# A change to a kernel

A Trainium2 kernel in raw Bass. Each change is traced through the code before it is run; then its result is given, and at the end why.

## The inputs

From the reference program:

~~~python
D_MODEL = 1024
BATCH = 1
SEQ = 512
DEPTH = 1
HEAD_DIM = 64
D_ATTN = D_MODEL // 2
D_RWKV = D_MODEL - D_ATTN
N_Q_HEADS = D_ATTN // HEAD_DIM
N_KV_HEADS = max(1, N_Q_HEADS // 4)
Q_PER_KV = N_Q_HEADS // N_KV_HEADS
D_KV = N_KV_HEADS * HEAD_DIM
WINDOW = 128
BLOCK = 128
N_BUCKETS = 32
MAX_DISTANCE = 128
N_RWKV_HEADS = D_RWKV // HEAD_DIM
LORA_DECAY = 64
LORA_ICLR = 64
LORA_GATE = 128
RWKV_COLS = 3 * D_RWKV + LORA_DECAY + LORA_ICLR + LORA_GATE
RWKV_SPLITS = (D_RWKV, 2 * D_RWKV, 3 * D_RWKV, 3 * D_RWKV + LORA_DECAY, 3 * D_RWKV + LORA_DECAY + LORA_ICLR)
D_IN = D_ATTN + 2 * D_KV + RWKV_COLS
D_FF = 4 * D_MODEL
CONV_WIDTH = 3
NORM_EPS = 1e-6
GN_EPS = 64e-5
NEG_INF = -1e30
DEPTH_2 = 2
ROT_DIM = HEAD_DIM // 4
ROPE_THETA = 500000.0
Q_BLOCK = 128
EPS = 1e-6
FOX_HEADS = D_MODEL // (2 * HEAD_DIM)
FOX_WIDTH = FOX_HEADS * HEAD_DIM
FOX_FGATE_BIAS = 3.0
DIFF_V_DIM = 2 * HEAD_DIM
DIFF_HEADS = D_MODEL // (2 * DIFF_V_DIM)
DSA_NOPE = HEAD_DIM - ROT_DIM
def setup_inputs(seed=0):
    out = dict(first_inputs(seed))
    for name, value in second_inputs(seed + 1).items():
        if name != "x":
            out[name + "_2"] = value
    return out
def setup_inputs(seed=0):
    import zlib
    import numpy as np
    out = dict(_drawn_inputs(seed))
    spreads = {}
    factors = {'norm_mix_post': 2.691,
     'norm_ffn_pre': 2.943,
     'norm_ffn_post': 3.988,
     'sinks': 4.297,
     'ln_x_g': 3.039,
     'attn_norm_2': 3.798,
     'ffn_norm_2': 4.288,
     'final_norm_2': 2.848,
     'ev_fgate_b_2': 5.496,
     'ev_lambda_q1_2': 3.653,
     'ev_lambda_k1_2': 2.684,
     'ev_subln_2': 7.25,
     'od_kv_norm_2': 8.0,
     'ffn_conv_b_2': 4.213}
    for name, (base, spread) in spreads.items():
        noise = np.random.default_rng([zlib.crc32(name.encode()), seed]).standard_normal(out[name].shape)
        drawn = base * np.exp(spread * noise) if base else spread * noise
        out[name] = __import__('jax').numpy.asarray(drawn.astype(out[name].dtype))
    for name, factor in factors.items():
        out[name] = (out[name] * factor).astype(out[name].dtype)
    return out
~~~

## The kernel

This version passes the check below. Parts that the changes do not touch are left out, as marked.

~~~python
from contextlib import ExitStack, contextmanager
import math
import numpy as np
import concourse.bass as bass
from concourse import mybir
ALU = mybir.AluOpType
ACT = mybir.ActivationFunctionType
AX = mybir.AxisListType
F32 = mybir.dt.float32
F32R = mybir.dt.float32r
P = 128
D = 1024
KD = D // P
# ... lines 14 to 16 left out
NH = 8
# ... lines 18 to 29 left out
CST = {}
# ... lines 31 to 44 left out
def constants():
    c = np.zeros((P, CST_W), np.float32)
    def put(name, a):
        lo, hi = CST[name]
# ... lines 49 to 102 left out
def _program(nc, a, out, whole):
    names = [0]
    def sb(ctx, name, shape, dt=F32, side=None):
# ... lines 106 to 129 left out
    bank = [banks[:, i, :] for i in range(8)]
    scratch = nc.dram_tensor("scratch", (NH, RLEN), F32, kind="Internal").ap()
    forgets = nc.dram_tensor("forgets", (NH, S), F32, kind="Internal").ap()
    xT = sb(whole, "xT", [P, KD, S])
    cst = sb(whole, "cst", [P, 3 * P])
    ident, ones, pair = (cst[:, i * P:(i + 1) * P] for i in range(3))
# ... lines 136 to 143 left out
        feed["hi"], feed["lo"] = (sb(feed["scope"], n, [P, KD, S], F32R, "right") for n in ("xhi", "xlo"))
# ... lines 145 to 148 left out
    at = 0
# ... lines 150 to 165 left out
    RAW, CUT, AHEAD = 2, 4, 2
# ... lines 167 to 171 left out
    w_hi, w_lo, w_used = (sig(n, True) for n in ("w_hi", "w_lo", "w_used"))
# ... lines 173 to 234 left out
    def three_passes(pe, acc, b, n, hi, lo, first, last, ready=None):
        for k in range(n):
            if ready:
                pe.wait_ge(ready.h, k + 1)
            pe.matmul(acc, whi[b][:, k, :], hi(k), start=first and k == 0, stop=False)
            pe.matmul(acc, whi[b][:, k, :], lo(k), start=False, stop=False)
            mm = pe.matmul(acc, wlo[b][:, k, :], hi(k), start=False, stop=last and k == n - 1)
        return mm
    act_chain, dve_chain = sig("act_chain", True), sig("dve_chain", True)
    def cst_dma(sp, dst, name, signal, rows_=P):
        lo, hi = CST[name]
        sp.dma_start(dst, a["cst"][0:rows_, lo:hi]).then_inc(signal.h, 16)
    class Tables:
# ... lines 248 to 256 left out
        def sp(self, sp):
            sp.dma_start(self.pi, a["positions_2"][0:1, :].broadcast_to([P, S])).then_inc(self.got.h, 16)
# ... lines 259 to 280 left out
    def setup():
        with ExitStack() as ctx:
# ... lines 283 to 285 left out
            hi, lo, acc = feed["hi"], feed["lo"], feed["acc"]
# ... lines 287 to 301 left out
            def _(pe):
                pe.wait_ge(s_p.h, 16 * len(rows_of))
                pe.wait_ge(s_x.h, 32)
                pe.transpose(bank[7][:, 0:NROW], prow[0:NROW, :], ident[0:NROW, 0:NROW]).then_inc(packed.h, 1)
# ... lines 306 to 312 left out
            def _(dve):
                dve.wait_ge(packed.h, 1)
                dve.tensor_copy(pcol[:, :], bank[7][:, 0:NROW]).then_inc(taken.h, 1)
                for k in range(KD + 1):
                    if k < KD:
                        dve.wait_ge(turned.h, k + 1)
                        dve.tensor_copy(xT[:, k, :], bank[k][:, :]).then_inc(taken.h, 1)
# ... lines 320 to 330 left out
            def _(act):
                for k in range(KD):
                    act.wait_ge(taken.h, k + 2)
                    act.activation(hi[:, k, :], xT[:, k, :], ACT.Identity, scale=col("norm_mix_pre", k)).then_inc(uppered.h, 1)
                    if k >= 3:
                        act.wait_ge(summed.h, k - 2)
                    act.activation(sq[:, k % 2, :] if k else acc, xT[:, k, :], ACT.Square).then_inc(squared.h, 1)
                for s in range(AHEAD):
                    split_hi(act, s)
    class Rstd:
        def __init__(self, ctx, n, width, eps, base):
            self.n, self.width, self.eps, self.base = n, width, eps, base
            self.st = sb(ctx, "st", [P, 3, NT * n])
# ... lines 344 to 358 left out
        def act(self, act):
            act.wait_ge(self.meaned.h, 1)
            act.activation(self.st[:, 1, :], self.st[:, 0, :], ACT.Sqrt).then_inc(self.rooted.h, 1)
        def dve(self, dve):
            dve.wait_ge(self.ready.h, 1)
            dve.tensor_scalar(self.st[:, 0, :], bank[self.base][:, 0:NT * self.n], 1.0 / self.width, self.eps, ALU.mult, ALU.add)\
               .then_inc(self.meaned.h, 1)
            dve.wait_ge(self.rooted.h, 1)
            dve.reciprocal(self.st[:, 2, :], self.st[:, 1, :]).then_inc(self.inverted.h, 1)
        def of(self, q=0):
            return bank[self.base - q][:, :]
    def norm(src, n, width, eps, finish, groups=1):
        with ExitStack() as ctx:
            sq = sb(ctx, "sq", [P, n, S])
            squared, added = sig("squared"), sig("added")
# ... lines 374 to 382 left out
            def _(pe):
                for q in range(groups):
                    if per > 1:
                        pe.wait_ge(added.h, (q + 1) * (per - 1))
# ... lines 387 to 392 left out
            def _(dve):
                chain = Chain(dve, dve_chain)
                for k in range(n):
                    if k % per:
                        x = sq[:, k - k % per, :]
                        dve.wait_ge(squared.h, k + 1)
                        dve.tensor_tensor(x, x, sq[:, k, :], ALU.add).then_inc(added.h, 1)
                        added.n += 1
                        dve.wait_ge(added.h, added.n)
# ... lines 402 to 405 left out
    class Ready:
        TILES, SUMS, SPREAD = 0, -1, 0
# ... lines 408 to 423 left out
    class Post:
        TILES, SUMS, SPREAD = 3, 3, 4
# ... lines 426 to 438 left out
        def act(self, act):
            self.first.act(act)
            for k in range(KD):
                act.wait_ge(self.moved.h, k + 1)
                act.activation(self.hi[:, k, :], xT[:, k, :], ACT.Identity, scale=col(self.scale[0], self.scale[1] + k)).then_inc(self.uppered.h, 1)
                act.activation(self.src[:, k, :], xT[:, k, :], ACT.Square).then_inc(self.squared.h, 1)
        def act_after(self, act):
            self.rs.act(act)
        def dve(self, dve):
# ... lines 448 to 450 left out
            for k in range(KD + 1):
# ... lines 452 to 458 left out
                if k < KD:
                    dve.wait_ge(self.scaled.h, k + 1)
                    dve.tensor_tensor(xT[:, k, :], self.y[k % 2], xT[:, k, :], ALU.add).then_inc(self.moved.h, 1)
# ... lines 462 to 469 left out
    class Cut:
        def __init__(self, src, hi, lo, n=KD):
            self.n = n
            self.src, self.hi, self.lo, self.uppered, self.ready, self.known = src, hi, lo, sig("uppered"), sig("ready"), None
        def act(self, act):
            for k in range(self.n):
                act.activation(self.hi[:, k, :], self.src[:, k, :], ACT.Copy).then_inc(self.uppered.h, 1)
        def dve(self, dve, chain):
            for k in range(self.n):
                dve.wait_ge(self.uppered.h, k + 1)
                dve.tensor_tensor(self.lo[:, k, :], self.src[:, k, :], self.hi[:, k, :].bitcast(F32), ALU.subtract).then_inc(self.ready.h, 1)
# ... lines 481 to 496 left out
        def __init__(self, ctx, cosT, sinT, banks_=(4, 5, 6)):
# ... lines 498 to 520 left out
    def in_turn(pe, s0, tiles_, hi, lo, ready):
        for k in range(KD):
            pe.wait_ge(ready.h, k + 1)
            for m in range(tiles_):
# ... lines 525 to 530 left out
                if k == KD - 1:
                    mm.then_inc(w_used.h, 1)
    def project(n, dst, lead=None, side=None, post=None, before=None):
        s0 = state["s"]
        hi, lo, rs = feed["hi"], feed["lo"], feed["rs"]
# ... lines 536 to 540 left out
        with ExitStack() as ctx:
# ... lines 542 to 559 left out
            def _(pe):
# ... lines 561 to 567 left out
                for m in range(n):
                    s = s0 + m
                    if m >= tiles_:
# ... lines 571 to 573 left out
                        three_passes(pe, bank[m % 4][:, :], s % CUT, KD, lambda k: hi[:, k, :], lambda k: lo[:, k, :], True, True)\
                            .then_inc(w_used.h, 1)
# ... lines 576 to 583 left out
            def _(act):
# ... lines 585 to 591 left out
                for m in range(n):
                    if m >= AHEAD or not lead:
                        split_hi(act, s0 + m + AHEAD)
                    act.wait_ge(w_used.h, s0 + m + 1)
# ... lines 596 to 612 left out
    def project_out(oT, scale, mixed=None, make_side=None, nk=KD):
        s0, n = state["s"], KD
        free, moved, uppered, squared, summed = (sig(x) for x in ("free", "moved", "uppered", "squared", "summed"))
        with ExitStack() as ctx:
            hi, lo = sb(ctx, "hi", [P, nk, S], F32R), sb(ctx, "lo", [P, nk, S], F32R)
# ... lines 618 to 631 left out
            def _(pe):
                for m in range(n):
# ... lines 634 to 637 left out
                    three_passes(pe, bank[m % 4][:, :], s % CUT, nk, lambda k: hi[:, k, :], lambda k: lo[:, k, :], True, True,
                                 lead.ready if m == 0 else None).then_inc(w_used.h, 1)
# ... lines 640 to 642 left out
            def _(act):
                lead.act(act)
                for m in range(n):
# ... lines 646 to 648 left out
                    to = sq[:, m % 2, :] if m else acc
                    if side:
                        side.act(act, m)
                    if mixed is not None:
                        act.wait_ge(lead.ready.h, KD)
                        act.wait_ge(w_used.h, s0 + m + 1)
                        act.activation(mixed[:, m, :], bank[m % 4][:, :], ACT.Copy)
                        act.activation(to, bank[m % 4][:, :], ACT.Square).then_inc(free.h, 1)
                    else:
                        act.wait_ge(free.h, m + 1)
                        act.activation(feed["hi"][:, m, :], xT[:, m, :], ACT.Identity, scale=col(scale[0], scale[1] + m)).then_inc(uppered.h, 1)
                        act.activation(to, xT[:, m, :], ACT.Square).then_inc(squared.h, 1)
            @block.vector
            def _(dve):
                lead.dve(dve, None)
                for m in range(n + 1):
                    if mixed is None and m < n:
                        dve.wait_ge(w_used.h, s0 + m + 1)
                        dve.tensor_tensor(xT[:, m, :], bank[m % 4][:, :], xT[:, m, :], ALU.add).then_inc(free.h, 1)
                    if mixed is None and m >= 1:
                        dve.wait_ge(uppered.h, m)
                        dve.scalar_tensor_tensor(feed["lo"][:, m - 1, :], xT[:, m - 1, :], col(scale[0], scale[1] + m - 1),
                                                 feed["hi"][:, m - 1, :].bitcast(F32), ALU.mult, ALU.subtract)
                    if m >= 2:
                        dve.wait_ge((free if mixed is not None else squared).h, m)
# ... lines 674 to 679 left out
    def ffn(w_up, ff, w_down, conv, first, pairs, parts, func, add, acc_to, make_lead=None, tail=None):
        hi, lo, rs, acc = feed["hi"], feed["lo"], feed["rs"], feed["acc"]
        with ExitStack() as ctx:
# ... lines 683 to 702 left out
            def hi_in_loop(act, s, i, n):
                act.wait_ge(loaded[s % RAW].h, i * PER + arrived[s])
                act.wait_ge(w_used.h, i * 4 + (s - CUT + 1))
                act.activation(whi[s % CUT][:, 0:n, :], raw[s % RAW][:, 0:n, :], ACT.Copy).then_inc(w_hi.h, 1)
            def lo_in_loop(pool, s, i, n):
                pool.wait_ge(w_hi.h, i * 4 + (s + 1))
                lower(pool, s % RAW, s % CUT, n).then_inc(w_lo.h, 1)
# ... lines 710 to 738 left out
            def _(pe):
                def up(i, hold, j0=0, j1=4):
                    for j in range(j0, j1):
# ... lines 742 to 744 left out
                        three_passes(pe, bank[j][:, :], (up0 + j) % CUT, KD, lambda k: hi[:, k, :], lambda k: lo[:, k, :], True, True)\
                            .then_inc(w_used.h, 1)
# ... lines 747 to 762 left out
                def down(i, hold):
                    for j, (mt, k0, n) in enumerate(slots):
# ... lines 765 to 769 left out
                        three_passes(pe, bank[4 + mt][:, :], (dn0 + j) % CUT, n, lambda k: ghi[:, k0 + k, :],
                                     lambda k: glo[:, k0 + k, :], k0 == 0, k0 + n == pairs).then_inc(w_used.h, 1)
# ... lines 772 to 775 left out
            def _(act):
# ... lines 777 to 807 left out
                def follow(m):
                    act.wait_ge(taken.h, m + 1)
                    if tail[0] == "feed":
                        act.activation(hi[:, m, :], xT[:, m, :], ACT.Identity, scale=col(tail[1], tail[2] + m)).then_inc(uppered.h, 1)
# ... lines 812 to 834 left out
            def _(dve):
# ... lines 836 to 839 left out
                def scale(i, j):
                    dve.wait_ge(w_used.h, i * 4 + (up0 + j + 1))
# ... lines 842 to 875 left out
                with dve.Fori(0, dns) as i:
                    for j, (mt, k0, n) in enumerate(slots):
                        if k0 + n == pairs:
                            dve.wait_ge(w_used.h, i * 4 + (dn0 + j + 1))
# ... lines 880 to 892 left out
    class Attention:
        FLIP, WEIGH, STORE = 2, 3, 4
        def __init__(self, ctx, units, s_banks, t_banks, o_banks, sink=None, lam=None, buffers=4):
# ... lines 896 to 914 left out
        def pe(self, pe, i):
# ... lines 916 to 931 left out
            if 0 <= u < self.U:
                pe.wait_ge(self.normed.h, u + 1)
                for j in range(self.J):
                    n = u * self.J + j
                    if n >= len(self.t_banks):
                        was = n - len(self.t_banks)
                        pe.wait_ge(self.ptaken[was % self.J].h, was // self.J + 1)
                    for g, b, at in self.flat(u, j):
                        mm = pe.transpose(bank[self.t_banks[n % len(self.t_banks)]][:, at:at + P], self.ex[u % self.NE][:, g, b * P:(b + 1) * P], ident)
                    mm.then_inc(self.flipped.h, 1)
            u = i - self.WEIGH
            if 0 <= u < self.U:
                x, o = self.units[u], bank[self.o_banks[u % len(self.o_banks)]]
                nb = x["w"] // P
                for taken in self.ptaken:
# ... lines 947 to 949 left out
                for b, values in enumerate(x["values"]):
                    for g, v in enumerate(values):
                        p = self.pt[(u * self.J + g) % (2 * self.J) if self.J == 2 else u % 2]
                        at = (g * x["w"] if self.joined else 0) + b * P
                        r0, r1 = (0, P) if self.lam is not None else (g * HD, g * HD + HD)
                        mm = pe.matmul(o[r0:r1, 0:P], v, p[:, at:at + P], start=b == 0, stop=b == nb - 1, skip_group_check=True)
                mm.then_inc(self.weighed.h, 1)
        def dve(self, dve, i):
            chain = Chain(dve, dve_chain)
            u = i
            if u < self.U:
                x = self.units[u]
                w, banks_ = x["w"], self.s_banks[u % len(self.s_banks)]
                dve.wait_ge(self.scored.h, u + 1)
                if u >= self.NE:
                    dve.wait_ge(self.flipped.h, (u - self.NE + 1) * self.J)
                for g in range(2):
                    ins = dve.tensor_tensor_reduce(self.ex[u % self.NE][:, g, 0:w], bank[banks_[g]][:, 0:w], x["bias"][g], -HD ** -0.5,
                                                    3e38 if self.sink is None else x["nsink"][g], ALU.add, ALU.min, self.f(u, "neg", g))
                if self.sink is None:
# ... lines 970 to 974 left out
            if 0 <= u < self.U:
                w, e = self.units[u]["w"], self.ex[u % self.NE]
                if self.J == 2 and u >= 1:
# ... lines 978 to 980 left out
                if self.sink is not None:
# ... lines 982 to 984 left out
                if self.lam is None:
# ... lines 986 to 988 left out
                else:
                    dve.tensor_scalar(self.f(u, "den", 1), self.f(u, "inv", 1), self.lam, None, ALU.mult)
                    chain(dve.tensor_scalar(e[:, 0, 0:w], e[:, 0, 0:w], self.f(u, "inv", 0), None, ALU.mult))
                    dve.scalar_tensor_tensor(e[:, 0, 0:w], e[:, 1, 0:w], self.f(u, "den", 1), e[:, 0, 0:w], ALU.mult, ALU.add)\
                        .then_inc(self.normed.h, 1)
            if self.J == 2 and i == self.U + 1:
                self.second(dve, self.U - 1)
            u = i - self.STORE
            if 0 <= u < self.U:
                dve.wait_ge(self.weighed.h, u + 1)
                dve.tensor_copy(self.units[u]["dst"], bank[self.o_banks[u % len(self.o_banks)]][:, 0:P]).then_inc(self.otaken.h, 1)
        def second(self, dve, u):
            w, n = self.units[u]["w"], 2 * u + 1
            if u >= 2:
                dve.wait_ge(self.weighed.h, u - 1)
# ... lines 1004 to 1009 stand in the diff
                act.wait_ge(self.ready.h, u + 1)
                for g in range(2):
                    ins = act.activation(e[:, g, 0:w], e[:, g, 0:w], ACT.Exp, bias=self.f(u, "neg", g), scale=-1.0, accum_out=self.f(u, "sum", g))
# ... lines 1013 to 1027 stand in the diff
            block = ctx.enter_context(stage())
            @block.tensor
            def _(pe):
                for i in range(at.U + 4):
                    at.pe(pe, i)
            @block.vector
            def _(dve):
                for i in range(at.U + 5):
                    at.dve(dve, i)
            @block.scalar
            def _(act):
                for i in range(at.U + 4):
                    at.act(act, i)
    def turn(pairs):
        flipped, taken = sig("flipped"), sig("taken")
        with ExitStack() as ctx:
            block = ctx.enter_context(stage())
            @block.tensor
            def _(pe):
                for n, (_, srcs) in enumerate(pairs):
                    if n >= 8:
                        pe.wait_ge(taken.h, n - 7)
                    for q, src in enumerate(srcs):
                        mm = pe.transpose(bank[n % 8][:, q * P:(q + 1) * P], src, ident)
                    mm.then_inc(flipped.h, 1)
            @block.vector
            def _(dve):
                for n, (dst, srcs) in enumerate(pairs):
                    dve.wait_ge(flipped.h, n + 1)
                    dve.tensor_copy(dst, bank[n % 8][:, 0:len(srcs) * P].rearrange("p (q c) -> p q c", q=len(srcs))).then_inc(taken.h, 1)
    def rwkv(r, k, v, zg, cs, aa, kk, level, before, upto, pc, oT):
        with ExitStack() as ctx:
# ... lines 1060 to 1069 left out
            with ExitStack() as c2:
# ... lines 1071 to 1080 left out
                i4 = ident.rearrange("p (o n) -> p o n", o=1).broadcast_to([P, 4, P])
                flat = lambda b: b.rearrange("p (h n) -> p h n", h=4)
                def m4(mask):
                    return mask.rearrange("p (o n) -> p o n", o=1).broadcast_to([P, 4, P])
                def four(kind, hf=0, l=0):
                    return [(kind, hf, g, l) for g in range(NG)]
                def two(kind, hf):
                    return [(kind, hf, x, 0) for x in range(2)]
# ... lines 1089 to 1243 left out
                def _(dve):
# ... lines 1245 to 1264 left out
                    def advance(c):
# ... lines 1266 to 1269 left out
                        dve.tensor_tensor(z[:, c + 1, :, :], zn[:, :, :] if c else state,
                                          pc[:, :, c:c + 1].broadcast_to([P, 4, HD]), ALU.mult).then_inc(z_done.h, 1)
# ... lines 1272 to 1291 left out
                def _(act):
                    for n, (kind, hf, g, l) in enumerate(order):
# ... lines 1294 to 1296 left out
                        if kind in TURNS:
                            act.activation(TURNS[kind][1][:, g, :], bank[n % 8][:, :], ACT.Copy).then_inc(copied.h, 1)
                            continue
                        to, i = {"t": (T, g), "y": (u0, hf * 2 + g), "u": (u0, hf * 2 + g), "w": (wt, hf * 2 + g)}[kind]
                        dst = to[:, i, :, :]
                        act.activation(dst.rearrange("p a b -> p (a b)"), bank[n % 8][:, :], ACT.Copy).then_inc(copied.h, 1)
                    for t in range(NT):
                        act.wait_ge(summed.h, t + 1)
                        for q in range(2):
                            act.activation(oT[q * HD:q * HD + HD, :, t * P:(t + 1) * P], bank[6 + q][q * HD:q * HD + HD, :].rearrange("p (a b) -> p a b", a=4),
                                           ACT.Copy).then_inc(otk.h, 1)
            with ExitStack() as c5:
                gm, gd, g1, g2, g3, g4, rooted, inverted, spread, got = (
                    sig(n) for n in ("mean", "centred", "squared", "summed", "meaned", "gate", "rooted", "inverted", "spread", "got"))
                st = sb(c5, "st", [P, 3, NT * NH])
# ... lines 1312 to 1338 left out
                def _(act):
# ... lines 1340 to 1343 left out
                    act.activation(st[:, 1, :], st[:, 0, :], ACT.Sqrt).then_inc(rooted.h, 1)
                @block.vector
                def _(dve):
# ... lines 1347 to 1353 left out
                    dve.wait_ge(rooted.h, 1)
                    dve.reciprocal(st[:, 2, :], st[:, 1, :]).then_inc(inverted.h, 1)
# ... lines 1356 to 1398 left out
    def enter_one(ctx, r, k, v, zt, zg, cs, aa, kk, level, before, upto, pc, qT, kvv, bias, sinks, nsinks):
        N, s0 = len(in1), state["s"]
# ... lines 1401 to 1405 left out
        hi, lo, rs = feed["hi"], feed["lo"], feed["rs"]
        pad, df, ep = sb(ctx, "pad", [P, S + 1]), sb(ctx, "df", [P, S]), sb(ctx, "ep", [P, 4, S])
        inside, lora, st = sb(ctx, "inside", [P, S]), sb(ctx, "lora", [P, S]), sb(ctx, "st", [P, 3, NT * NH])
# ... lines 1409 to 1412 left out
        row_made, row_taken, stored, flipped, biased, values_turned = (
            sig(x) for x in ("row_made", "row_taken", "stored", "flipped", "biased", "values_turned"))
        tanhed, lifted, gates, scanned, squared, summed, bounded, rooted, inverted, spread, normed, bonus_in, bonus_sum, bonus, exped = (
# ... lines 1416 to 1420 left out
        def _(sp):
# ... lines 1422 to 1425 left out
            sp.dma_start(sinks[:, :], a["sinks"][0:1, :].broadcast_to([P, NH])).then_inc(table_in.h, 16)
# ... lines 1427 to 1438 left out
        def _(pe):
            lead.pe_sums(pe)
            for m in range(N):
# ... lines 1442 to 1445 left out
                three_passes(pe, bank[m % 4][:, :], s % CUT, KD, lambda k_: hi[:, k_, :], lambda k_: lo[:, k_, :], True, True).then_inc(w_used.h, 1)
# ... lines 1447 to 1468 left out
                if 0 <= j < 4:
# ... lines 1470 to 1483 left out
                    pe.matmul(bank[7][:, :], flip[:, :], shifted[:, 2 * j:2 * j + 2, :].rearrange("p h x -> p (h x)"),
                              start=True, stop=True).then_inc(flipped.h, 1)
# ... lines 1486 to 1499 left out
        def _(act):
# ... lines 1501 to 1504 left out
            for m in range(N):
# ... lines 1506 to 1528 left out
                if m == 9:
                    act.wait_ge(bounded.h, 1)
                    act.activation(st[:, 1, :], st[:, 0, :], ACT.Sqrt).then_inc(rooted.h, 1)
# ... lines 1532 to 1537 left out
                if 0 <= j < 4:
                    act.wait_ge(flipped.h, j + 1)
                    act.activation(bias[:, 2 * j:2 * j + 2, :].rearrange("p h x -> p (h x)"), bank[7][:, :], ACT.Copy).then_inc(biased.h, 1)
# ... lines 1541 to 1543 left out
        def _(dve):
# ... lines 1545 to 1548 left out
            for m in range(N):
                split_lo(dve, s0 + m + AHEAD)
                dve.wait_ge(w_used.h, s0 + m + 1)
# ... lines 1552 to 1568 left out
                if m == 8:
                    dve.wait_ge(summed.h, 4)
                    dve.tensor_scalar(st[:, 0, :], bank[7][:, 0:NT * NH], 1e-24, None, ALU.max).then_inc(bounded.h, 1)
                if m == 9:
                    dve.wait_ge(rooted.h, 1)
                    dve.reciprocal(st[:, 2, :], st[:, 1, :]).then_inc(inverted.h, 1)
# ... lines 1575 to 1599 left out
    def local_attention(qT, kvv, bias, sinks, nsinks, oT):
        units = []
# ... lines 1602 to 1612 left out
        attend(units, sink=True)
    def enter_even(ctx, f, bq, bk, bv, vtb, aq, ak, av, vta, ob, mask, ident_r, mask_r, lam, lam_init):
        N, s0 = len(in_ev), state["s"]
        V0, AF, A0 = 8, 12, 13
# ... lines 1617 to 1619 left out
        hi, lo, rs = feed["hi"], feed["lo"], feed["rs"]
# ... lines 1621 to 1624 left out
        units = []
# ... lines 1626 to 1630 left out
        at = Attention(ctx, units, [(2, 3)], [4], [5, 6], lam=lam, buffers=2)
        START = 14
        free, got, summed, exped, made, did, spreading, stored, vb_turned, vb_taken, va_turned, va_taken = (
# ... lines 1634 to 1643 left out
        def _(sp):
            sp.dma_start(fb, a["ev_fgate_b_2"].rearrange("o h -> h o")).then_inc(got.h, 16)
            for i, n in enumerate(("q1", "q2", "k1", "k2")):
                sp.dma_start(ls[:, i, :], a[f"ev_lambda_{n}_2"][0:1, :].broadcast_to([P, HD])).then_inc(got.h, 16)
# ... lines 1648 to 1661 left out
        def _(pe):
# ... lines 1663 to 1670 left out
            in_turn(pe, s0, lead.TILES, hi, lo, lead.ready)
            for m in range(N):
                if m >= lead.TILES:
# ... lines 1674 to 1680 left out
                    if step(m, 0) == at.FLIP:
                        pe.wait_ge(vb_taken.h, NT)
                    if step(m, 0) >= 0:
                        at.pe(pe, step(m, 0))
                    dense(m, KD // 2, KD).then_inc(w_used.h, 1)
                    if step(m, 1) >= 0:
                        at.pe(pe, step(m, 1))
                if m == lead.SUMS:
                    lead.pe_sums(pe)
                if m == lead.SPREAD:
# ... lines 1691 to 1697 left out
                if m in (V0 + 4, V0 + 5):
                    for t in (2 * (m - V0 - 4), 2 * (m - V0 - 4) + 1):
# ... lines 1700 to 1702 left out
                        for q in range(4):
                            mm = pe.transpose(bank[4 + t % 2][:, q * P:(q + 1) * P], bv[:, q, t * P:(t + 1) * P], ident)
                        mm.then_inc(vb_turned.h, 1)
                if A0 + 5 <= m < A0 + 9:
                    t = m - A0 - 5
                    pe.wait_ge(free.h, A0 + 4)
                    if t:
                        pe.wait_ge(va_taken.h, t)
                    for q in range(4):
                        mm = pe.transpose(bank[7][:, q * P:(q + 1) * P], av[:, q, t * P:(t + 1) * P], ident)
                    mm.then_inc(va_turned.h, 1)
        @block.scalar
        def _(act):
            chain = Chain(act, act_chain)
            for s in range(s0, s0 + AHEAD):
                split_hi(act, s + AHEAD)
            lead.act(act)
            for m in range(N):
                if m >= AHEAD:
                    split_hi(act, s0 + m + AHEAD)
                if m == lead.SUMS:
                    lead.act_after(act)
                if m == 8:
                    act.wait_ge(got.h, 96)
                    act.activation(mask_r, mask[:, S - P:S], ACT.Copy)
                    act.activation(ident_r, ident, ACT.Copy)
                    act.wait_ge(summed.h, 1)
                    act.activation(sm[:, :], sm[:, :], ACT.Exp).then_inc(exped.h, 1)
                if m in (V0 + 5, V0 + 6):
# ... lines 1732 to 1737 stand in the diff
                if m == AF + 3:
                    act.wait_ge(made.h, 1)
# ... lines 1740 to 1749 stand in the diff
            dve.memset(mask[:, 0:S - P], 0.0)
            lead.dve(dve)
            dve.wait_ge(lead.known.h, 1)
            for m in range(N):
                if step(m, 0) >= 0:
                    at.dve(dve, step(m, 0))
                dve.wait_ge(w_used.h, s0 + m + 1)
                free.by(dve.tensor_tensor(dst[m], bank_of(m), rs, ALU.mult))
                if step(m, 1) >= 0:
                    at.dve(dve, step(m, 1))
                n = m - 6
                if 0 <= n < 8:
                    rot.dve(dve, dst[n])
                if m == 5:
                    dve.wait_ge(got.h, 96)
                    chain(dve.tensor_tensor(pr[:, :, :], ls[:, 0:2, :], ls[:, 2:4, :], ALU.mult))
# ... lines 1766 to 1775 left out
                    chain(dve.tensor_tensor(y, y, w, ALU.subtract))
                    chain(dve.tensor_tensor_scan(w, y, y, 0.0, ALU.add, ALU.max))
                    dve.tensor_scalar(w, w, HD ** 0.5, None, ALU.mult).then_inc(spreading.h, 1)
            assert step(N, 0) >= at.U + 4
            for i in range(step(N, 0), at.U + 5):
                at.dve(dve, i)
        state["s"] += N
    def fox(aq, ak, vta, forget, oT, ident_r, mask_r, lam_init):
        s0, n = state["s"], KD
        with ExitStack() as ctx:
            units = []
            for m in range(NH // 2):
                for q in range(NT):
                    w = (q + 1) * P
                    units.append(dict(maps=[(aq[p0:p0 + HD, m, q * P:w], ak[p0:p0 + HD, m, 0:w]) for p0 in (0, HD)], w=w,
# ... lines 1791 to 1804 stand in the diff
            block = ctx.enter_context(stage(pool_part))
            @block.sync
            def _(sp):
                for m in range(n):
# ... lines 1809 to 1875 stand in the diff
        with ExitStack() as fx:
            aq, ak = (sb(fx, n, [P, 4, S]) for n in ("aq", "ak"))
            vta = sb(fx, "vta", [P, NT, 4, P])
            ident_r, mask_r = sb(fx, "ident_r", [P, P], F32R), sb(fx, "mask_r", [P, P], F32R)
            with ExitStack() as pr:
                bq, bk = (sb(pr, n, [P, 4, S]) for n in ("bq", "bk"))
                vtb, mask, lam = sb(pr, "vtb", [P, NT, 4, P]), sb(pr, "mask", [P, S]), sb(pr, "lam", [P, 1])
                enter_even(pr, f, bq, bk, oT[:, 4:8, :], vtb, aq, ak, oT[:, 0:4, :], vta, oT[:, 4:8, :], mask, ident_r[:, :], mask_r[:, :],
                           lam[:, 0:1], lam_init)
            close_feed()
            fox(aq, ak, vta, f, oT, ident_r, mask_r, lam_init)
    class RotateTiles(Side):
        def __init__(self, ctx, tiles_, cosT, sinT):
            self.tiles, self.rot = tiles_, Rotate(ctx, cosT, sinT)
        def sp(self, sp):
# ... lines 1891 to 1898 left out
    class Indexer(Side):
        ROUNDS = TOPK // 8
        def __init__(self, ctx, iq, ik, ciw, keep, masks, ukp, wuv, rotated, kr_at, ckv, ckv_at, cosT, sinT):
# ... lines 1902 to 1906 left out
            self.part = sb(ctx, "part", [P, 3, S])
# ... lines 1908 to 1910 left out
            (self.got, self.turned, self.logit, self.clipped, self.added, self.found, self.struck, self.squared, self.summed,
             self.meaned, self.rooted) = (sig(n) for n in ("got", "turned", "logit", "clipped", "added", "found", "struck",
                                                           "squared", "summed", "meaned", "rooted"))
# ... lines 1914 to 1920 left out
        def first_pe(self, pe):
            for t in range(NT):
                mm = pe.transpose(bank[7][:, t * P:(t + 1) * P], self.ciw[:, t * P:(t + 1) * P], ident)
            mm.then_inc(self.turned.h, 1)
            for x, (n, h) in enumerate(self.order):
# ... lines 1926 to 1930 left out
        def first_act(self, act):
            for x, (n, h) in enumerate(self.order):
                act.wait_ge(self.logit.h, x + 1)
                if x >= 3:
                    act.wait_ge(self.added.h, x - 2)
                act.activation(self.part[:, x % 3, 0:(n + 1) * P], bank[4 + x % 3][:, 0:(n + 1) * P], ACT.Relu).then_inc(self.clipped.h, 1)
# ... lines 1937 to 1945 left out
        def act(self, act, m):
# ... lines 1947 to 1949 left out
            if m == 14:
                act.wait_ge(self.meaned.h, 1)
                act.activation(self.sq[:, :], self.part[:, 0, :], ACT.Sqrt).then_inc(self.rooted.h, 1)
        def dve(self, dve, chain, free):
# ... lines 1954 to 1957 left out
            for x, (n, h) in enumerate(self.order):
                w = (n + 1) * P
                sc, part = self.score[:, n - 1, 0:w], self.part[:, x % 3, 0:w]
# ... lines 1961 to 1963 left out
                else:
                    dve.wait_ge(self.added.h, x)
                    self.added.by(dve.scalar_tensor_tensor(sc, part, self.iwt[:, n, h:h + 1], sc, ALU.mult, ALU.add))
            dve.wait_ge(self.got.h, 80)
            dve.wait_ge(self.added.h, len(self.order))
# ... lines 1969 to 1973 left out
            for i in range(self.ROUNDS):
# ... lines 1975 to 1984 left out
                if i == self.ROUNDS - 5:
                    dve.wait_ge(self.summed.h, 1)
                    dve.tensor_scalar(self.part[:, 0, :], bank[7][:, :], 1.0 / P, EPS, ALU.mult, ALU.add).then_inc(self.meaned.h, 1)
# ... lines 1988 to 2001 left out
            dve.wait_ge(self.rooted.h, 1)
            chain(dve.reciprocal(self.part[:, 1, :], self.sq[:, :]))
            chain(dve.scalar_tensor_tensor(self.ckv, self.ckv, col("kv_norm"), self.part[:, 1, :], ALU.mult, ALU.mult))
    def odd_mixer(cosT, sinT, oT):
        with ExitStack() as ctx:
            sq_, sk_, sv_ = (sb(ctx, n, [P, 4, S]) for n in ("sq", "sk", "sv"))
            past, after = sb(ctx, "past", [P, P]), sb(ctx, "after", [P, P])
            with ExitStack() as ds:
# ... lines 2010 to 2015 left out
                with ExitStack() as pr:
                    iq, ik, ciw = sb(pr, "iq", [P, 2, S]), sb(pr, "ik", [P, S]), sb(pr, "ciw", [P, S])
                    with ExitStack() as c1:
                        to = [iq[:, 0, :], iq[:, 1, :], ik[:, :], ciw[:, :]]
# ... lines 2020 to 2051 left out
                units = []
# ... lines 2053 to 2061 left out
    def stick_breaking(q, k, v, past, after, oT):
# ... lines 2063 to 2065 left out
        with ExitStack() as ctx:
# ... lines 2067 to 2071 left out
            zed, logs, masked, summed, args_, exped, cut, weighed, otk = (
# ... lines 2073 to 2076 left out
            def _(pe):
                for i in range(NH + 2):
# ... lines 2079 to 2098 left out
                    if 0 <= u < NH:
# ... lines 2100 to 2106 left out
                        mm.then_inc(weighed.h, 1)
            @block.scalar
            def _(act):
                chain = Chain(act, act_chain)
                act.preload_act_table_set("natural_log_exp_and_others")
                for i in range(NH + 2):
# ... lines 2113 to 2130 left out
                    if 0 <= u < NH:
                        p0 = u % 2 * HD
                        act.wait_ge(weighed.h, u + 1)
                        otk.by(act.activation(oT[p0:p0 + HD, 4 + u // 2, :], bank[7][p0:p0 + HD, :], ACT.Copy))
            @block.vector
            def _(dve):
                chain = Chain(dve, dve_chain)
                for i in range(NH + 1):
                    u = i - 1
                    if 0 <= u < NH:
                        w = aw[u % 2]
                        if u >= 2:
                            dve.wait_ge(weighed.h, u - 1)
# ... lines 2144 to 2160 left out
    def final():
        with ExitStack() as ctx:
# ... lines 2163 to 2178 left out
            def _(act):
                rs_.act(act)
                act.wait_ge(rs_.inverted.h, 1)
                for n in range(0, 2 * NT, 2):
                    act.wait_ge(turned.h, n + 1)
                    act.activation(res[:, n // NT, n % NT, :], bank[n][:, :], ACT.Identity, scale=rs_.st[:, 2, n % NT:n % NT + 1]).then_inc(copied[0].h, 1)
# ... lines 2185 to 2263 left out
~~~

## The check

Each version is built for the chip and then run in the instruction-level simulator with its race detector on. The run must end, and the outputs must be finite and agree with the reference within bounds. A version can fail by a data race, a semaphore race, a deadlock, NaN or inf, wrong values, a read of memory that it has not written, or a refusal by the build. The simulator fills memory that was never written with NaN and refuses most reads of bytes that still belong to an earlier tile. The race detector takes semaphore waits and drains, with what follows from them, as order. Queue order serves between TensorE's matmuls and transposes, except in the row-tile case below; on another engine it does not order a compute instruction's write after an earlier compute instruction's read, whatever the distance. It also counts as data races, when nothing orders them, two engines on one PSUM bank and 32-partition quadrant, reads included; two matmuls from different row tiles of one tiling mode into one bank and quadrant; and two Pool instructions in which different Q7 cores both read or both write the same 16 partitions, the cores being counted from each operand's start partition. A wait on an engine's compute instruction covers its earlier compute instructions. Most reads of SBUF or PSUM bytes last written under another tensor's name are refused, padding included.

## Change 1, to the kernel above

~~~diff
--- before.py
+++ after.py
@@ -1004,6 +1004,15 @@
             dve.wait_ge(self.flipped.h, n + 1)
             dve.tensor_copy(self.pt[n % 4][:, 0:w], bank[self.t_banks[n % len(self.t_banks)]][:, 0:w]).then_inc(self.ptaken[1].h, 1)
         def act(self, act, i):
+            u = i - self.FLIP
+            if 0 <= u < self.U:
+                w = self.units[u]["w"]
+                if u >= 2:
+                    act.wait_ge(self.weighed.h, u - 1)
+                act.wait_ge(self.flipped.h, u * self.J + 1)
+                to = 2 * w if self.joined else w
+                act.activation(self.pt[u * self.J % (2 * self.J)][:, 0:to], bank[self.t_banks[u * self.J % len(self.t_banks)]][:, 0:to], ACT.Copy)\
+                    .then_inc(self.ptaken[0].h, 1)
             u = i
             if u < self.U:
                 w, e = self.units[u]["w"], self.ex[u % self.NE]
@@ -1013,15 +1022,6 @@
                 if self.sink is not None:
                     ins = act.activation(self.f(u, "sink"), self.f(u, "sink"), ACT.Exp)
                 ins.then_inc(self.exped.h, 1)
-            u = i - self.FLIP
-            if 0 <= u < self.U:
-                w = self.units[u]["w"]
-                if u >= 2:
-                    act.wait_ge(self.weighed.h, u - 1)
-                act.wait_ge(self.flipped.h, u * self.J + 1)
-                to = 2 * w if self.joined else w
-                act.activation(self.pt[u * self.J % (2 * self.J)][:, 0:to], bank[self.t_banks[u * self.J % len(self.t_banks)]][:, 0:to], ACT.Copy)\
-                    .then_inc(self.ptaken[0].h, 1)
     def attend(units, sink=None, lam=None):
         with ExitStack() as ctx:
             at = Attention(ctx, units, [(0, 1), (2, 3)], [4, 5], [6, 7], sink, lam)
@@ -1732,6 +1732,10 @@
                     for t in (2 * (m - V0 - 5), 2 * (m - V0 - 5) + 1):
                         act.wait_ge(vb_turned.h, t + 1)
                         act.activation(vtb[:, t, :, :].rearrange("p m n -> p (m n)"), bank[4 + t % 2][:, :], ACT.Copy).then_inc(vb_taken.h, 1)
+                if A0 + 6 <= m < A0 + 10:
+                    t = m - A0 - 6
+                    act.wait_ge(va_turned.h, t + 1)
+                    act.activation(vta[:, t, :, :].rearrange("p m n -> p (m n)"), bank[7][:, :], ACT.Copy).then_inc(va_taken.h, 1)
                 for half in range(2):
                     if step(m, half) >= 0:
                         at.act(act, step(m, half))
@@ -1740,10 +1744,6 @@
                     chain(act.activation(y, af[0:NH, :], ACT.Abs))
                     chain(act.activation(y, y, ACT.Exp, scale=-1.0))
                     act.activation(y, y, ACT.Ln, bias=1.0).then_inc(did.h, 1)
-                if A0 + 6 <= m < A0 + 10:
-                    t = m - A0 - 6
-                    act.wait_ge(va_turned.h, t + 1)
-                    act.activation(vta[:, t, :, :].rearrange("p m n -> p (m n)"), bank[7][:, :], ACT.Copy).then_inc(va_taken.h, 1)
         @block.vector
         def _(dve):
             chain = Chain(dve, dve_chain)
@@ -1791,14 +1791,16 @@
                                       mask=(ident_r[:, :], mask_r[:, :]), bias=[forget[:, h, 0:w] for h in (2 * m, 2 * m + 1)],
                                       values=[[vta[:, b, m, p0:p0 + HD] for p0 in (0, HD)] for b in range(q + 1)],
                                       dst=oT[:, m, q * P:w]))
-            at = Attention(ctx, units, [(0, 1), (2, 3)], [4, 5], [6])
+            at = Attention(ctx, units, [(0, 1)], [2, 3], [4, 5])
             hi, lo = sb(ctx, "hi", [P, 4, S], F32R), sb(ctx, "lo", [P, 4, S], F32R)
             ob, sq, st, gain = oT[:, 4:8, :], sb(ctx, "sq", [P, 4, S]), sb(ctx, "st", [P, 3, 4 * NT]), sb(ctx, "gain", [P, 1])
             squared, summed, meaned, rooted, inverted, spread, finished, uppered, ready, half, added = (
                 sig(x) for x in ("squared", "summed", "meaned", "rooted", "inverted", "spread", "finished", "uppered", "ready", "half", "added"))
-            FIRST = 5
-            def part(i):
-                return (i - FIRST) // 2 if FIRST <= i < FIRST + 2 * n and (i - FIRST) % 2 == 0 else None
+            SUM, SPREAD = 1, 3
+            when = (7, 9, 11, 13, 15, 17, 18, 19)
+            part = {i: m for m, i in enumerate(when)}
+            def two(x):
+                return (2 * x, 2 * x + 1) if x in (0, 1) else ()
             def pool_part(pool):
                 for m in range(n):
                     split_lo(pool, s0 + m + AHEAD)
@@ -1809,67 +1811,65 @@
                     load(sp, s0 + LOADED + m)
             @block.tensor
             def _(pe):
-                for i in range(FIRST + 2 * n):
+                for i in range(at.U + 5):
                     at.pe(pe, i)
-                    if i == 0:
+                    if i == SUM:
                         for k in range(4):
                             pe.wait_ge(squared.h, k + 1)
                             for t in range(NT):
                                 mm = pe.matmul(bank[7][:, 4 * t + k:4 * t + k + 1], sq[:, k, t * P:(t + 1) * P], ones[:, 0:1], start=True, stop=True)
                         mm.then_inc(summed.h, 1)
-                    if 1 <= i < 5:
-                        k = i - 1
+                    for k in two(i - SPREAD):
                         pe.wait_ge(inverted.h, 1)
-                        if k:
-                            pe.wait_ge(finished.h, k + 1)
+                        if k >= 2:
+                            pe.wait_ge(finished.h, k)
                         for t in range(NT):
-                            mm = pe.matmul(bank[7][:, t * P:(t + 1) * P], st[:, 2, 4 * t + k:4 * t + k + 1].broadcast_to([P, P]), ident, start=True, stop=True)
+                            mm = pe.matmul(bank[6 + k % 2][:, t * P:(t + 1) * P], st[:, 2, 4 * t + k:4 * t + k + 1].broadcast_to([P, P]), ident, start=True, stop=True)
                         mm.then_inc(spread.h, 1)
-                    m = part(i)
-                    if m is not None:
+                    if i in part:
+                        m = part[i]
                         pe.wait_ge(w_lo.h, s0 + m + 1)
                         pe.wait_ge(ready.h, 4)
-                        if m:
-                            pe.wait_ge(added.h, m)
-                        three_passes(pe, bank[7][:, :], (s0 + m) % CUT, 4, lambda k: hi[:, k, :], lambda k: lo[:, k, :], True, True).then_inc(w_used.h, 1)
+                        if m >= 2:
+                            pe.wait_ge(added.h, m - 1)
+                        three_passes(pe, bank[6 + m % 2][:, :], (s0 + m) % CUT, 4, lambda k: hi[:, k, :], lambda k: lo[:, k, :], True, True).then_inc(w_used.h, 1)
             @block.scalar
             def _(act):
                 for k in range(4):
                     act.activation(sq[:, k, :], ob[:, k, :], ACT.Square).then_inc(squared.h, 1)
-                act.wait_ge(meaned.h, 1)
-                act.activation(st[:, 1, :], st[:, 0, :], ACT.Sqrt).then_inc(rooted.h, 1)
-                for i in range(FIRST + 2 * n):
+                for i in range(at.U + 5):
                     at.act(act, i)
-                    if 1 <= i < 5:
-                        k = i - 1
+                    if i == SUM + 1:
+                        act.wait_ge(meaned.h, 1)
+                        act.activation(st[:, 1, :], st[:, 0, :], ACT.Sqrt).then_inc(rooted.h, 1)
+                    for k in two(i - 1 - SPREAD):
                         act.wait_ge(finished.h, k + 2)
                         act.activation(hi[:, k, :], ob[:, k, :], ACT.Copy).then_inc(uppered.h, 1)
-                    m = part(i)
-                    if m is not None:
+                    if i in part:
+                        m = part[i]
                         split_hi(act, s0 + m + AHEAD)
             @block.vector
             def _(dve):
                 dve.tensor_scalar(gain[:, :], col("subln"), 1.0 - lam_init, None, ALU.mult).then_inc(finished.h, 1)
-                for i in range(FIRST + 2 * n):
+                for i in range(at.U + 5):
                     at.dve(dve, i)
-                    if i == 0:
+                    if i == SUM:
                         dve.wait_ge(summed.h, 1)
                         dve.tensor_scalar(st[:, 0, :], bank[7][:, 0:4 * NT], 1.0 / (2 * HD), EPS, ALU.mult, ALU.add).then_inc(meaned.h, 1)
+                    if i == SUM + 1:
                         dve.wait_ge(rooted.h, 1)
                         dve.reciprocal(st[:, 2, :], st[:, 1, :]).then_inc(inverted.h, 1)
-                    if 1 <= i < 5:
-                        k = i - 1
+                    for k in two(i - SPREAD):
                         dve.wait_ge(finished.h, 1)
                         dve.wait_ge(spread.h, k + 1)
-                        dve.scalar_tensor_tensor(ob[:, k, :], ob[:, k, :], gain[:, 0:1], bank[7][:, :], ALU.mult, ALU.mult).then_inc(finished.h, 1)
-                    if 2 <= i < 6:
-                        k = i - 2
+                        dve.scalar_tensor_tensor(ob[:, k, :], ob[:, k, :], gain[:, 0:1], bank[6 + k % 2][:, :], ALU.mult, ALU.mult).then_inc(finished.h, 1)
+                    for k in two(i - 2 - SPREAD):
                         dve.wait_ge(uppered.h, k + 1)
                         dve.tensor_tensor(lo[:, k, :], ob[:, k, :], hi[:, k, :].bitcast(F32), ALU.subtract).then_inc(ready.h, 1)
-                    m = part(i - 1)
-                    if m is not None:
+                    if i - 1 in part:
+                        m = part[i - 1]
                         dve.wait_ge(w_used.h, s0 + m + 1)
-                        dve.tensor_tensor(xT[:, m, :], bank[7][:, :], xT[:, m, :], ALU.add).then_inc(added.h, 1)
+                        dve.tensor_tensor(xT[:, m, :], bank[6 + m % 2][:, :], xT[:, m, :], ALU.add).then_inc(added.h, 1)
         state["s"] += n
     def even_mixer(oT, f):
         lam_init = 0.8 - 0.6 * math.exp(-0.3 * 0)
~~~

### Trace

1. Hunks in order.
   - `Attention.act`: the copy of unit i-2 (bank t to `pt`, `ptaken[0]`) moves ahead of the Exp of unit i. `attend`, `enter_even` and `fox` all use it.
   - `enter_even` scalar: the `vta` copy from bank 7 (`va_turned`, `va_taken`) moves ahead of `at.act`.
   - `fox` setup: banks go from s (0,1),(2,3), t 4,5, o 6 to s (0,1), t 2,3, o 4,5. `part` becomes a dict over `when`; `two`, `SUM`, `SPREAD` are new.
   - `fox` PE: sums at i=1 in bank 7; spreads at i=3,4 and products alternate banks 6 and 7; `finished` and `added` waits are shifted.
   - `fox` ACT: Sqrt moves from before the loop to i=2; `hi` copies at i=4,5.
   - `fox` DVE: mean at 1, reciprocal at 2, scaling at 3,4, `lo` at 5,6, adds one trip after each product.

2. Can the reordered `act` deadlock? At ACT trip i, the copy waits `flipped >= u*J+1` for u=i-2. PE trip i gives it after `normed >= i-1`, which DVE gives at trip i-1 from the Exp of unit i-2 (ACT trip i-2). For i=2: Exp 0 at ACT 0, normed 1 at DVE 1, flip 0 at PE 2, copy 0, then Exp 2. For i=15: copy 13 needs Exp 13, issued at ACT 13. For i=17 only copy 15 remains. DVE trip i needs the Exp of i-1, from ACT i-1. No cycle among the printed waits.

3. Does the reorder lose an order? An `exped` wait now covers more copies. A `ptaken[0]` wait for unit u used to cover Exp u+2 and now covers only Exp up to u+1. The users of `ptaken` printed are PE's bank reuse and `WEIGH`, which need the copies themselves. The flip reads `ex` behind `normed`. DVE's rewrite of `ex[u % NE]` waits `flipped >= (u-NE+1)*J`. For the small `f` slots, before reduce i DVE has done the normalising of i-2, after Exp i-2; in `fox` the old `ptaken` path into PE's trip i-1 (weigh i-4) also reached only Exp i-2, so nothing stronger went away there. `pt` is rewritten behind `weighed >= u-1`, which moved along with the copy.

4. `vta` copy: at m=19 ACT waits `va_turned >= 1`, raised at the end of PE's m=18. PE at m=19 waits `va_taken >= 1`, from ACT's m=19, now before its attention trips. At m=22 the fourth turn is from PE's m=21. The copy comes earlier only; bank 7 still alternates through the pair of semaphores.

5. `fox` banks. Are they disjoint between users? Scores 0,1; flips 2,3; outputs 4,5; side work 6,7. Two t banks with J=2: unit u uses bank 2 for g=0 and 3 for g=1. PE waits `ptaken[0] >= u` and `ptaken[1] >= u`; for u=1 these are copy 0 (ACT 2) and `second(0)` (DVE 2), both before PE 3 needs them. A single score pair means score i must follow reduce i-1. The lines with that wait (916 to 931) are left out; `enter_even` prints `[(2, 3)]` as one pair and DVE indexes by `u % len(self.s_banks)`. Reduce i-1 is in DVE trip i-1 and waits nothing from PE trip i, so a wait on it makes no cycle. The output wait at 947 to 949 is also left out; two o banks is the shape of both `attend` and `enter_even`. Products contract all 128 partitions, and the two 64-row score tiles go to banks 0 and 1, so no bank takes two row tiles of one tiling mode.

6. Sums, i=1. PE waits `squared` 1 to 4, raised by ACT before its loop. Columns 0 to 15 of bank 7 are written, each by a lone `start=True` matmul; the PSUM page of the Trainium skill says `first_mm` clears bits, not data, so earlier columns survive. DVE i=1 reads them and raises `meaned`. ACT i=2 runs `at.act(2)` (copy 0, Exp 2) and then Sqrt. DVE i=2 runs `at.dve(2)`, which provides `ready` 3 for Exp 2, then waits `rooted`. Does DVE block ACT there? Reduce 2 precedes that wait, and copy 0 needs only PE 2, so it does not.

7. Spreads. i=3: `two(0)` gives k=0 in bank 6 and k=1 in bank 7, after `inverted >= 1`. Bank 7's reader was the mean, which Sqrt waited for and the reciprocal followed, so it is ordered. i=4: k=2 waits `finished >= 2` (gain makes 1, k=0 makes 2), so bank 6 has been read; k=3 waits `finished >= 3`, so bank 7 has been read. DVE 3 supplies both after `at.dve(3)` and `spread` 1, 2 from PE 3. The rewrite of `ob` follows ACT's squares through `summed` and `inverted`.

8. `hi`/`lo`. ACT i=4: k=0,1 wait `finished >= 2, 3`; i=5: k=2,3 wait 4, 5, raised by DVE 4. DVE 5 waits `uppered` 1, 2; DVE 6 waits 3, 4. `ready` reaches 4 at DVE 6, before PE 7's first product. All four `hi` and `lo` slices are then written.

9. Products at i = 7, 9, 11, 13, 15, 17, 18, 19, eight for n=8. m=0 in bank 6 and m=1 in bank 7: the last spread readers (k=2, k=3) precede `ready` 4 on DVE, and a wait there covers earlier ones. m=2 waits `added >= 1`, the read of m=0; m=7 waits `added >= 6`, the read of m=5. DVE adds at 8, 10, 12, 14, 16, 18, 19, 20; the loop ends at U+4=20 with U=16, so m=7 is included. PE 19 needs the add at DVE 18: no cycle.

10. Weights. ACT's `split_hi(s0+m+2)` runs at trip `when[m]`. m=6 at PE 18 uses the split from ACT 15; m=7 at PE 19 uses ACT 17's, whose slot was used by m=3 at PE 13. The last split, ACT 19 for s0+9, reuses m=5's slot, used at PE 17. Pool and SP follow in stream order. Their queues have no attention waits, so the closer spacing of 17, 18, 19 can only make engines stall.

11. Legality and last trips. The new operands are PSUM banks 6 and 7 under fp32 matmuls and DVE reads with one PSUM input each; each output is 512 fp32 columns, one bank. No tile grows. The last store is at DVE 20 for unit 15, and `second(15)` at i=17.

12. No fault follows from the printed lines. The riskiest access is PE's reuse of score banks 0,1 each unit, whose wait is unprinted, though the one-pair form is in use in `enter_even`. The riskiest new printed access is bank 6/7 alternation, closed by `pe.wait_ge(finished.h, k)`, `ready >= 4` and `pe.wait_ge(added.h, m - 1)`. The forecast is a pass.

Verdict before the run: it passes the check (chance of passing: 88 in 100).

### Result

The version passed the check. It also gave the right result on a Trainium2 chip.

## Why change 1 passed

A near version deadlocked:

~~~text
DeadlockException: Deadlock detected!
simulate(): machine quiescent with 52 timeline(s) still parked — deadlock:
  core 0 I-8651: parked on SemWait { wait: SyncWait { sync_type: semaphore, id: 103, ant_name: Some("w_lo_22"), wait_mode: sem_ge_imm, wait_value: Some(154), wait_reg: None }, receive_overhead_ns: 0 }
  core 0 I-8834: parked on SemWait { wait: SyncWait { sync_type: semaphore, id: 166, ant_name: Some("ready_341"), wait_mode: sem_ge_imm, wait_value: Some(4), wait_reg: None }, receive_overhead_ns: 29 }
~~~

From that version to this one:

~~~diff
--- before.py
+++ after.py
@@ -1800,4 +1800,6 @@
             when = (7, 9, 11, 13, 15, 17, 18, 19)
             part = {i: m for m, i in enumerate(when)}
+            def two(x):
+                return (2 * x, 2 * x + 1) if x in (0, 1) else ()
             def pool_part(pool):
                 for m in range(n):
@@ -1818,6 +1820,5 @@
                                 mm = pe.matmul(bank[7][:, 4 * t + k:4 * t + k + 1], sq[:, k, t * P:(t + 1) * P], ones[:, 0:1], start=True, stop=True)
                         mm.then_inc(summed.h, 1)
-                    if SPREAD <= i < SPREAD + 4:
-                        k = i - SPREAD
+                    for k in two(i - SPREAD):
                         pe.wait_ge(inverted.h, 1)
                         if k >= 2:
@@ -1842,6 +1843,5 @@
                         act.wait_ge(meaned.h, 1)
                         act.activation(st[:, 1, :], st[:, 0, :], ACT.Sqrt).then_inc(rooted.h, 1)
-                    if SPREAD <= i - 1 < SPREAD + 4:
-                        k = i - 1 - SPREAD
+                    for k in two(i - 1 - SPREAD):
                         act.wait_ge(finished.h, k + 2)
                         act.activation(hi[:, k, :], ob[:, k, :], ACT.Copy).then_inc(uppered.h, 1)
@@ -1860,11 +1860,9 @@
                         dve.wait_ge(rooted.h, 1)
                         dve.reciprocal(st[:, 2, :], st[:, 1, :]).then_inc(inverted.h, 1)
-                    if SPREAD <= i < SPREAD + 4:
-                        k = i - SPREAD
+                    for k in two(i - SPREAD):
                         dve.wait_ge(finished.h, 1)
                         dve.wait_ge(spread.h, k + 1)
                         dve.scalar_tensor_tensor(ob[:, k, :], ob[:, k, :], gain[:, 0:1], bank[6 + k % 2][:, :], ALU.mult, ALU.mult).then_inc(finished.h, 1)
-                    if SPREAD <= i - 2 < SPREAD + 4:
-                        k = i - 2 - SPREAD
+                    for k in two(i - 2 - SPREAD):
                         dve.wait_ge(uppered.h, k + 1)
                         dve.tensor_tensor(lo[:, k, :], ob[:, k, :], hi[:, k, :].bitcast(F32), ALU.subtract).then_inc(ready.h, 1)
~~~

The tightest place is the first output product. PE's trip 7 (`when` starts at 7) executes `pe.wait_ge(ready.h, 4)`, so all four `lo` slices must exist without anything from PE's trip 8.

`for k in two(i - SPREAD)` handles two slices per trip. Scaling runs at trips 3 and 4, `hi` at ACT trips 4 and 5, and `lo` at DVE trips 5 and 6. DVE trip 6 needs at most `scored` 7, which PE's trip 6 supplies, so `ready` reaches 4.

The near version took one slice per trip: scaling at 3 to 6, `hi` at 4 to 7, `lo` at 5 to 8. The fourth `ready` increment stood in DVE trip 8, behind `at.dve(8)`, whose `dve.wait_ge(self.scored.h, u + 1)` asks for 9. PE's trip 8 would give that, but PE is held in trip 7. The cycle closes.

The message names `ready_341` with `wait_value: Some(4)` at I-8834, which fits that PE wait. I-8651 on `w_lo_22` at 154 is likely weight traffic stalled behind it; the message does not name its engine.

The rule comes from the code and the message: each engine runs its trips in order, so a wait must be met by trips not queued behind its own completion.

The trace in hindsight. The forecast was right. Step 8 decided it: `ready` reaches 4 at DVE 6, before PE 7's product.
Step 11 is false three times. "The last store is at DVE 20 for unit 15": `u = i - self.STORE` with `STORE` 4 gives trip 19; trip 20 holds the last add. "each output is 512 fp32 columns": the sums write 1 column and each spread matmul writes 128; only the products write 512. "fp32 matmuls": the products' `hi` and `lo` are `F32R`.
Step 5 rested on left-out score and output waits, and step 10 on unprinted pool and load bodies. The pass settles both for these runs.

To carry over. When side work is interleaved by trip number into a loop whose engines wait on each other, compute the trip of the last increment a wait needs, and check that this trip needs nothing from the waiting engine's later trips.
